# A change to a kernel

A Trainium2 kernel in Tile for eight cores. Each change is traced through the code before it is run; then its result is given, and at the end why.

## The reference

~~~python
import jax, jax.numpy as jnp
from jax import lax
import numpy as np
D_MODEL = 2048
BATCH = 1
SEQ = 256
DEPTH = 1
CHUNK = 64
CONV_WIDTH = 1024
CONV_K = 3
SGU_WIDTH = 1024
SGU_HEADS = 8
SGU_HEAD_DIM = SGU_WIDTH // SGU_HEADS
SGU_BLOCK = 128
N_BRANCH = 2
IN_COLS = 3 * CONV_WIDTH + 2 * SGU_WIDTH + N_BRANCH * D_MODEL
N_GROUPS = 4
EXPERTS_PER_GROUP = 4
N_EXPERTS = N_GROUPS * EXPERTS_PER_GROUP
TOP_K_INNER = 2
D_EXPERT = D_MODEL // 4
EPS = 1e-6
kernel_name = 'hybrid_shortconv_sgu_hiermoe_block'
def rms_norm(x, g):
    xf = x.astype(jnp.float32)
    y = xf * lax.rsqrt(jnp.mean(xf * xf, axis=-1, keepdims=True) + EPS)
    return (y * g.astype(jnp.float32)).astype(x.dtype)
def layer_norm(x, g, b):
    xf = x.astype(jnp.float32)
    mu = jnp.mean(xf, axis=-1, keepdims=True)
    xc = xf - mu
    y = xc * lax.rsqrt(jnp.mean(xc * xc, axis=-1, keepdims=True) + EPS)
    return (y * g.astype(jnp.float32) + b.astype(jnp.float32)).astype(x.dtype)
def causal_depthwise_conv(z, w):
    c = z.shape[-1]
    return lax.conv_general_dilated(
        z, w[:, None, :].astype(z.dtype), window_strides=(1,),
        padding=[(CONV_K - 1, 0)], dimension_numbers=('NWC', 'WIO', 'NWC'),
        feature_group_count=c)
def short_conv_mixer(b_gate, c_gate, h_in, conv_w):
    return b_gate * causal_depthwise_conv(c_gate * h_in, conv_w)
def spatial_gating_mixer(z, ln_g, ln_b, w_s, b_s):
    bsz, s, _ = z.shape
    z = jax.nn.gelu(z)
    u, v = jnp.split(z, 2, axis=-1)
    v = layer_norm(v, ln_g, ln_b)
    chunk_id = jnp.arange(SGU_BLOCK) // CHUNK
    mask = chunk_id[None, :] <= chunk_id[:, None]
    w = jnp.where(mask[None], w_s, jnp.zeros_like(w_s)).astype(v.dtype)
    vb = v.reshape(bsz, s // SGU_BLOCK, SGU_BLOCK, SGU_HEADS, SGU_HEAD_DIM)
    vm = jnp.einsum('hij,bnjhc->bnihc', w, vb) + b_s.T.astype(v.dtype)[:, :, None]
    return u * vm.reshape(bsz, s, SGU_WIDTH)
def hierarchical_moe(x, w_rg, b_rg, w_re, b_re, w_gate, w_up, w_down):
    bsz, s, d = x.shape
    t = x.reshape(-1, d)
    tf = t.astype(jnp.float32)
    p_group = jax.nn.softmax(tf @ w_rg.astype(jnp.float32) + b_rg.astype(jnp.float32), axis=-1)
    pg, g_idx = lax.top_k(p_group, 1)
    oh_g = jax.nn.one_hot(g_idx[:, 0], N_GROUPS, dtype=jnp.float32)
    exp_logits = (tf @ w_re.astype(jnp.float32) + b_re.astype(jnp.float32)).reshape(-1, N_GROUPS, EXPERTS_PER_GROUP)
    sel_logits = jnp.einsum('tg,tge->te', oh_g, exp_logits)
    pe, e_idx = lax.top_k(jax.nn.softmax(sel_logits, axis=-1), TOP_K_INNER)
    pe = pe / jnp.sum(pe, axis=-1, keepdims=True)
    w_inner = jnp.einsum('tk,tke->te', pe, jax.nn.one_hot(e_idx, EXPERTS_PER_GROUP, dtype=jnp.float32))
    gate = ((pg * oh_g)[:, :, None] * w_inner[:, None, :]).reshape(-1, N_EXPERTS).astype(x.dtype)
    hid = jax.nn.silu(jnp.einsum('td,edf->tef', t, w_gate)) * jnp.einsum('td,edf->tef', t, w_up)
    y = jnp.einsum('tef,efd->td', hid * gate[:, :, None], w_down)
    return y.reshape(bsz, s, d)
def setup_float32(seed: int = 0) -> dict:
    key = jax.random.key(0)
    ks = jax.random.split(key, 20)
    f32 = jnp.float32
    nrm = lambda k, shape, scale: jax.random.normal(k, shape, f32) * scale
    L = DEPTH
    return {
        'x': jax.random.normal(ks[0], (BATCH, SEQ, D_MODEL), f32),
        'norm_mix_g': 1.0 + nrm(ks[1], (L, D_MODEL), 0.02),
        'w_in': nrm(ks[2], (L, D_MODEL, IN_COLS), D_MODEL ** -0.5),
        'conv_w': nrm(ks[3], (L, CONV_K, CONV_WIDTH), CONV_K ** -0.5),
        'sgu_ln_g': 1.0 + nrm(ks[4], (L, SGU_WIDTH), 0.02),
        'sgu_ln_b': nrm(ks[5], (L, SGU_WIDTH), 0.02),
        'sgu_w_s': nrm(ks[6], (L, SGU_HEADS, SGU_BLOCK, SGU_BLOCK), SGU_BLOCK ** -0.5),
        'sgu_b_s': 1.0 + nrm(ks[7], (L, SGU_HEADS, SGU_BLOCK), 0.02),
        'w_up_conv': nrm(ks[8], (L, CONV_WIDTH, D_MODEL), CONV_WIDTH ** -0.5),
        'w_up_sgu': nrm(ks[9], (L, SGU_WIDTH, D_MODEL), SGU_WIDTH ** -0.5),
        'w_out': nrm(ks[10], (L, D_MODEL, D_MODEL), D_MODEL ** -0.5),
        'norm_ffn_g': 1.0 + nrm(ks[11], (L, D_MODEL), 0.02),
        'w_router_group': nrm(ks[12], (L, D_MODEL, N_GROUPS), D_MODEL ** -0.5),
        'b_router_group': nrm(ks[13], (L, N_GROUPS), 0.01),
        'w_router_expert': nrm(ks[14], (L, D_MODEL, N_EXPERTS), D_MODEL ** -0.5),
        'b_router_expert': nrm(ks[15], (L, N_EXPERTS), 0.01),
        'w_exp_gate': nrm(ks[16], (L, N_EXPERTS, D_MODEL, D_EXPERT), D_MODEL ** -0.5),
        'w_exp_up': nrm(ks[17], (L, N_EXPERTS, D_MODEL, D_EXPERT), D_MODEL ** -0.5),
        'w_exp_down': nrm(ks[18], (L, N_EXPERTS, D_EXPERT, D_MODEL), D_EXPERT ** -0.5),
        'norm_final_g': 1.0 + nrm(ks[19], (D_MODEL,), 0.02),
    }
def reference_float32(x, norm_mix_g, w_in, conv_w, sgu_ln_g, sgu_ln_b, sgu_w_s, sgu_b_s,
              w_up_conv, w_up_sgu, w_out, norm_ffn_g, w_router_group, b_router_group,
              w_router_expert, b_router_expert, w_exp_gate, w_exp_up, w_exp_down,
              norm_final_g):
    h = x
    splits = [CONV_WIDTH, 2 * CONV_WIDTH, 3 * CONV_WIDTH, 3 * CONV_WIDTH + 2 * SGU_WIDTH]
    for l in range(DEPTH):
        xn = rms_norm(h, norm_mix_g[l])
        proj = xn @ w_in[l]
        b_c, c_c, h_c, z_s, gate_logits = jnp.split(proj, splits, axis=-1)
        y_conv = short_conv_mixer(b_c, c_c, h_c, conv_w[l]) @ w_up_conv[l]
        y_sgu = spatial_gating_mixer(z_s, sgu_ln_g[l], sgu_ln_b[l], sgu_w_s[l], sgu_b_s[l]) @ w_up_sgu[l]
        g_conv, g_sgu = jnp.split(jax.nn.sigmoid(gate_logits), 2, axis=-1)
        h = h + (g_conv * y_conv + g_sgu * y_sgu) @ w_out[l]
        h = h + hierarchical_moe(rms_norm(h, norm_ffn_g[l]), w_router_group[l], b_router_group[l],
                                 w_router_expert[l], b_router_expert[l],
                                 w_exp_gate[l], w_exp_up[l], w_exp_down[l])
    return rms_norm(h, norm_final_g)
_drawn_inputs = setup_float32
def setup_float32(seed=0):
    import zlib
    import numpy as np
    out = dict(_drawn_inputs(seed))
    spreads = {}
    factors = {'sgu_ln_g': 8.0,
     'sgu_ln_b': 8.0,
     'sgu_b_s': 5.62,
     'norm_ffn_g': 3.001,
     'b_router_group': 8.0,
     'b_router_expert': 8.0,
     'norm_final_g': 2.91}
    for name, (base, spread) in spreads.items():
        noise = np.random.default_rng([zlib.crc32(name.encode()), seed]).standard_normal(out[name].shape)
        drawn = base * np.exp(spread * noise) if base else spread * noise
        out[name] = __import__('jax').numpy.asarray(drawn.astype(out[name].dtype))
    for name, factor in factors.items():
        out[name] = (out[name] * factor).astype(out[name].dtype)
    return out
def setup_inputs():
    return {k: jnp.asarray(v).astype(jnp.bfloat16) for k, v in setup_float32(0).items()}
def reference(**inputs):
    out = reference_float32(**{k: v.astype(jnp.float32) for k, v in inputs.items()})
    return jax.tree.map(lambda v: v.astype(jnp.bfloat16), out)
~~~

## The kernel

This version passes the check below. Lines that stand in the diff are not repeated here, as marked.

~~~python
import concourse.bass as bass
# ... lines 2 to 7 stand in the diff
AX = mybir.AxisListType
ALL = ("core_a", "core_b", "hbm")
GROUPS = [list(range(8))]
EPS = 1e-6
D = 2048
C = 64
WINDOW = 4
def input_shard_spec():
    return {
        "w_up_conv": (None, None, ALL),
        "w_up_sgu": (None, None, ALL),
        "w_out": (None, None, ALL),
        "norm_ffn_g": (None, ALL),
        "w_router_group": (None, ALL, None),
        "w_router_expert": (None, ALL, None),
        "w_exp_gate": (None, ALL, None, None),
        "w_exp_up": (None, ALL, None, None),
        "w_exp_down": (None, ALL, None, None),
        "norm_final_g": (ALL,),
    }
def kernel(tc, ins, outs):
    nc = tc.nc
    V, S, G, T, SP = nc.vector, nc.scalar, nc.gpsimd, nc.tensor, nc.sync
    out = outs[0]
    x = ins["x"][0]
    w_in = ins["w_in"][0]
    SYNC = mybir.DependencyInfo(mybir.DependencyClass.Sync, mybir.DependencyReason.DATA)
    from contextlib import ExitStack
    with ExitStack() as es:
        es.enter_context(nc.allow_non_contiguous_dma(reason="small parameters"))
        P1 = es.enter_context(tc.sbuf_pool(name="main", bufs=1))
        PS = es.enter_context(tc.psum_pool(name="ps", bufs=8))
        def sb(shape, dt, name, tag=None):
            return P1.tile(shape, dt, name=name, tag=tag or name)
        def bank(name, dt=F32):
            return PS.tile([128, 512] if dt == F32 else [128, 1024], dt, name=name, tag="bank")
        sp_pid = SP.partition_id()
        v_pid = V.partition_id()
        inflight = []
        def load(dst, src):
            i = SP.dma_start(out=dst, in_=src)
# ... lines 49 to 54 stand in the diff
        gmr = sb([16, 128], BF, "gmr")
        S.dma_start(out=gmr[:], in_=ins["norm_mix_g"][0].rearrange("(k p) -> k p", p=128))
        wsi = sb([128, 2, 128], BF, "wsi")
        S.dma_start(out=wsi[:], in_=ins["sgu_w_s"][0].rearrange("h i j -> i h j")[:, bass.ds(qa * 2, 2), :])
        lnb = sb([1, 256], BF, "lnb")
        S.dma_start(out=lnb[:], in_=ins["sgu_ln_b"][:, bass.ds(qa * 256, 256)])
        bsr = sb([1, 2, 128], BF, "bsr")
        S.dma_start(out=bsr[:], in_=ins["sgu_b_s"][:, bass.ds(qa * 2, 2), :])
        x_sb = sb([128, 2, D], BF, "x_sb")
        for hf in range(2):
            for blk in range(2):
                load(x_sb[:, blk, hf * 1024:hf * 1024 + 1024], x[blk * 128:(blk + 1) * 128, hf * 1024:hf * 1024 + 1024])
        w_pk = w_in.rearrange("(k p) c -> p k c", p=128)
        win = {}
        for nm, off in (("A", 1024 + t4 * 3072), ("B", 2048 + t4 * 1024), ("C", 0)):
# ... lines 70 to 82 stand in the diff
            wg_gate.append(t)
            for q in range(4):
                load(t[:, q * 4:q * 4 + 4, :], w_pk[:, q * 4:q * 4 + 4, bass.ds(sp_pid * 256 + off, 256)])
        wupc = sb([128, 8, 256], BF, "wupc")
        wups = sb([128, 8, 256], BF, "wups")
        for t, key in ((wups, "w_up_sgu"), (wupc, "w_up_conv")):
            for q in range(2):
                load(t[:, q * 4:q * 4 + 4, :], ins[key][0].rearrange("(k p) c -> p k c", p=128)[:, q * 4:q * 4 + 4, :])
        wout = sb([128, 16, 256], BF, "wout")
# ... lines 92 to 109 stand in the diff
                wexp[nm, e] = sb([128, 16, 512], BF, f"we_{nm}{e}")
            for q in range(8):
                for e in range(2):
                    load(wexp[nm, e][:, q * 2:q * 2 + 2, :],
                         ins[key][0, e].rearrange("(k p) f -> p k f", p=128)[:, q * 2:q * 2 + 2, :])
        dio = sb([128, 128], mybir.dt.int32, "dio")
        G.iota(dio[:], [[1, 128]], base=0, channel_multiplier=-1)
        diof = sb([128, 128], F32, "diof")
        V.tensor_copy(diof[:], dio[:])
        idf = sb([128, 128], F32, "idf")
# ... lines 120 to 125 stand in the diff
        V.memset(onesf[:], 1.0)
        onesb = sb([128, 128], BF, "onesb")
        V.memset(onesb[:], 1.0)
        io64i = sb([128, C], mybir.dt.int32, "io64i")
        G.iota(io64i[:], [[1, C]], base=1, channel_multiplier=0)
        io64 = sb([128, C], F32, "io64")
        V.tensor_copy(io64[:], io64i[:])
        mhalf = sb([128, 2], F32, "mhalf")
        V.memset(mhalf[:], -0.5)
        tie = sb([128, 4, 4], F32, "tie")
        V.memset(tie[:], 0.0)
        for e in range(1, 4):
            V.memset(tie[:, e, 0:e], 1.0)
        def rsqrt(dst, ssum, scale, n):
            t = sb([128, n], F32, dst.tensor.name + "_v")
# ... lines 141 to 150 stand in the diff
            replica_groups=GROUPS, sems=12,
            shared_outs=[st_l[:], ys_l[:], m_l[:], lg_l[:], o_l[:]]))
        semi = iter(cc.sems)
        def send(dst, src, pat="R p f -> S p R f", **kw):
            s = next(semi)
            kw = kw or dict(repeat=pat)
            inc = cc.remote_dma_broadcast_einops(dst, src, remote_sem=s, **kw)
            return lambda: cc.wait_inc(s, inc, acquire=[dst])
        gmix = sb([128, 16], F32, "gmix")
        pgm = bank("pgm", BF)
# ... lines 161 to 222 stand in the diff
                T.transpose(pvT[:, blk * 256 + cb * 128:blk * 256 + cb * 128 + 128],
                            vg[:, cb, blk * 128:blk * 128 + 128], idf[:])
        stt = sb([128, 12], F32, "stt")
# ... lines 226 to 235 stand in the diff
        pw = bank("pw", BF)
        pT = bank("pT")
        T.matmul(pT[:, 256:512], onesb[0:1, :], lnb[:], start=True, stop=True)
        S.copy(lnbb[:], pT[:, 256:512])
        for hd in range(2):
            T.transpose(pw[:, hd * 128:hd * 128 + 128], wsi[:, hd, :], idb[:])
        S.copy(WT[:].rearrange("p h i -> p (h i)"), pw[:, 0:256])
        G.memset(WT[64:128, :, 0:64], 0.0)
        for hd in range(2):
            hs = slice(hd * 128, hd * 128 + 128)
# ... lines 246 to 265 stand in the diff
        for blk in range(2):
            stb = sb([128, 4, 6], F32, f"stb{blk}")
# ... lines 268 to 308 stand in the diff
            for e in range(2):
                wd[e, f] = t[:, e]
                load(wd[e, f], ins["w_exp_down"][0, e].rearrange("(f p) c -> f p c", p=128)[f])
        rbf = sb([128, 20], F32, "rbf")
        G.tensor_copy(rbf[:], rb[:])
        gftf = sb([128, 2], F32, "gftf")
        G.tensor_copy(gftf[:], gft[:])
        wrf = sb([128, 2, 20], F32, "wrf")
        for j in range(2):
            G.tensor_scalar(wrf[:, j, :], wr[:, j, :], gftf[:, j:j + 1], None, OP.mult)
        got_ys()
        pup = {}
        for blk in range(2):
            for j, wt in ((1, wups), (0, wupc)):
                p = bank(f"pup{j}{blk}")
                pup[j, blk] = p
                for db in range(2):
# ... lines 326 to 332 stand in the diff
        pv3 = lambda p: p[:, 0:256].rearrange("p (d t) -> p d t", d=2)
        for blk in range(2):
            tb = slice(blk * 128, blk * 128 + 128)
            V.scalar_tensor_tensor(mb[:, blk], th[0][:, :, tb], 1.0, pv3(pup[1, blk]), OP.add, OP.mult)
            V.scalar_tensor_tensor(ma[:, blk], th[1][:, :, tb], 1.0, pv3(pup[0, blk]), OP.add, OP.mult)
            V.tensor_tensor(mT[:, blk], ma[:, blk], mb[:, blk], OP.add)
            got_m.append(send(m_l[:, blk].rearrange("p r d t -> p r (d t)"), mT[:, blk].rearrange("p d t -> p (d t)")))
        hres = sb([128, 2, 256], F32, "hres")
        hb = sb([128, 2, 256], BF, "hb")
        hT = sb([128, 2, 256], F32, "hT", "th1")
        sq = sb([128, 256], BF, "sq")
        lgp = sb([128, 2, 21], F32, "lgp")
        got_h = []
        plg = bank("plg")
        for blk in range(2):
            got_m[blk]()
# ... lines 349 to 356 stand in the diff
                T.transpose(pht[:, j * 128:j * 128 + 128], hres[:, blk, j * 128:j * 128 + 128], idf[:])
            S.copy(hT[:, blk, :], pht[:, 0:256])
            V.tensor_tensor(hb[:, blk, :], hres[:, blk, :], gffn[:], OP.mult)
            for j in range(2):
                T.matmul(plg[:, blk * 20:blk * 20 + 20], hT[:, blk, j * 128:j * 128 + 128], wrf[:, j, :],
                         start=j == 0, stop=j == 1)
            V.tensor_copy(lgp[:, blk, 0:20], plg[:, blk * 20:blk * 20 + 20])
            if blk == 0:
                got_h.append(send(h_l[:, 0], hb[:, 0, :]))
        got_lg = send(lg_l[:], lgp[:].rearrange("p b q -> p (b q)"))
        got_h.append(send(h_l[:, 1], hb[:, 1, :]))
        got_lg()
        lgs = sb([128, 2, 21], F32, "lgs")
        V.tensor_reduce(lgs[:].rearrange("p b q -> p (b q)"), lg_l[:].rearrange("p r q -> p q r"), AX.X, OP.add)
        rs2 = sb([128, 2], F32, "rs2")
        rsqrt(rs2[:], lgs[:, :, 20], 1.0 / D, 2)
        L = sb([128, 2, 20], F32, "L")
        V.tensor_tensor(L[:], lgs[:, :, 0:20], rs2[:].unsqueeze(2).to_broadcast([128, 2, 20]), OP.mult)
        V.tensor_tensor(L[:], L[:], rbf[:].unsqueeze(1).to_broadcast([128, 2, 20]), OP.add)
        L10 = L[:].rearrange("p b (g e) -> p (b g) e", e=4)
        mx = sb([128, 10], F32, "mx")
        V.tensor_reduce(mx[:], L10, AX.X, OP.max)
        E = sb([128, 2, 20], F32, "E")
        E10 = E[:].rearrange("p b (g e) -> p (b g) e", e=4)
        V.tensor_tensor(E10, L10, mx[:].unsqueeze(2).to_broadcast([128, 10, 4]), OP.subtract)
        S.activation(E[:], E[:], AF.Exp)
        GT = sb([128, 10, 4, 4], F32, "GT")
        EQ = sb([128, 10, 4, 4], F32, "EQ")
        Lp = L10.unsqueeze(2).to_broadcast([128, 10, 4, 4])
        Le = L10.unsqueeze(3).to_broadcast([128, 10, 4, 4])
        V.tensor_tensor(EQ[:], Lp, Le, OP.is_equal)
        V.tensor_tensor(EQ[:], EQ[:], tie[:].unsqueeze(1).to_broadcast([128, 10, 4, 4]), OP.mult)
        V.tensor_tensor(GT[:], Lp, Le, OP.is_gt)
        V.tensor_tensor(GT[:], GT[:], EQ[:], OP.add)
        rank = sb([128, 2, 5, 4], F32, "rank")
        V.tensor_reduce(rank[:].rearrange("p b g e -> p (b g) e"), GT[:], AX.X, OP.add)
        ohg = sb([128, 2, 4], F32, "ohg")
        V.tensor_scalar(ohg[:], rank[:, :, 0, :], 0.0, None, OP.is_equal)
        Ab = sb([128, 2, 4, 4], BF, "Ab")
        for blk in range(2):
            V.scalar_tensor_tensor(Ab[:, blk], rank[:, blk, 1:5, :], 1.5,
                                   ohg[:, blk].unsqueeze(2).to_broadcast([128, 4, 4]), OP.is_lt, OP.mult)
        A16 = Ab[:].rearrange("p b g e -> p b (g e)")
        pp = bank("pp")
        T.matmul(pp[:, 0:16], utri[:], A16[:, 0, :], start=True, stop=True)
        T.matmul(pp[:, 16:32], onesb[:], A16[:, 0, :], start=True, stop=False)
        T.matmul(pp[:, 16:32], utri[:], A16[:, 1, :], start=False, stop=True)
        pos = sb([128, 2, 16], F32, "pos")
        V.scalar_tensor_tensor(pos[:], pp[:, 0:32].rearrange("p (b e) -> p b e", b=2), 1.0, A16, OP.add, OP.mult)
        Pob = sb([128, 2, 2, C], BF, "Pob")
        poso = sb([128, 2, 2], F32, "poso")
# ... lines 408 to 414 stand in the diff
        got_h[1]()
        x2T = sb([128, 16, 2 * C], BF, "x2T", "wupc")
        for kg in range(4):
            pgt = bank("pgt")
            for k4 in range(4):
                k = kg * 4 + k4
                for blk in range(2):
                    T.matmul(pgt[:, k4 * 128:k4 * 128 + 128], h_l[:, blk, k // 2, (k % 2) * 128:(k % 2) * 128 + 128],
                             Pobf[:, blk, :], start=blk == 0, stop=blk == 1)
            if kg % 2:
                V.tensor_copy(x2T[:, kg * 4:kg * 4 + 4, :], pgt[:].rearrange("p (k s) -> p k s", k=4))
            else:
                S.copy(x2T[:, kg * 4:kg * 4 + 4, :], pgt[:].rearrange("p (k s) -> p k s", k=4))
        RW = sb([128, 2, 3], F32, "RW")
        ws = sb([128, 2], F32, "ws")
        pgs = sb([128, 2], F32, "pgs")
        V.tensor_reduce(pgs[:], E[:, :, 0:4], AX.X, OP.add)
        WE = sb([128, 2, 16], F32, "WE")
        V.tensor_tensor(WE[:], A16, E[:, :, 4:20], OP.mult)
        V.tensor_reduce(ws[:], WE[:], AX.X, OP.add)
        V.tensor_tensor(ws[:], ws[:], pgs[:], OP.mult)
        V.reciprocal(ws[:], ws[:])
        V.tensor_tensor(RW[:, :, 1:3], WE[:, :, bass.ds(v_pid * 2, 2)], ws[:].unsqueeze(2).to_broadcast([128, 2, 2]), OP.mult)
        V.tensor_copy(RW[:, :, 0], rs2[:])
        psl = bank("psl")
        for blk in range(2):
            T.matmul(psl[:, 0:3], Po[:, blk, :], RW[:, blk, :], start=blk == 0, stop=blk == 1)
        rss = sb([128, 3], F32, "rss")
        V.tensor_scalar(rss[:, 0:1], psl[:, 0:1], 0.5, None, OP.mult)
        V.tensor_tensor(rss[:, 1:2], rss[:, 0:1], psl[:, 0:1], OP.mult)
        for e in range(2):
            q = slice(e * 64, e * 64 + 64)
            V.tensor_tensor(rss[q, 2:3], rss[q, 1:2], psl[q, 1 + e:2 + e], OP.mult)
        Pall = sb([128, 2, 16, C], BF, "Pall", "win_g1")
        Gt = sb([128, 2, 8, 128], BF, "Gt", "xT")
        for blk in range(2):
            V.tensor_tensor(Pall[:, blk], io64[:].unsqueeze(1).to_broadcast([128, 16, C]),
                            pos[:, blk, :].unsqueeze(2).to_broadcast([128, 16, C]), OP.is_equal)
        pge = bank("pge")
        pue = bank("pue")
        for k in range(16):
            for e in range(2):
                T.matmul(pge[e * 64:e * 64 + 64, :], x2T[:, k, e * C:e * C + C], wexp["g", e][:, k, :],
                         start=k == 0, stop=k == 15)
# ... lines 459 to 465 stand in the diff
                         start=k == 0, stop=k == 15)
        for blk in range(2):
            pgT = bank("pgT", BF)
            for r in range(8):
# ... lines 470 to 476 stand in the diff
            phT = bank("phT", BF)
            for f in range(2):
                T.transpose(phT[:, f * 128:f * 128 + 128], hid[:, hf * 256 + f * 128:hf * 256 + f * 128 + 128], idb[:])
            (V.tensor_copy if hf else S.copy)(hidT[:, hf * 2:hf * 2 + 2, :], phT[:, 0:256].rearrange("p (f s) -> p f s", f=2))
        py = [bank(f"py{j}") for j in range(4)]
        def wcols(e, f, j):
            hf, rq = j // 2, j % 2
            return wd[e, f].rearrange("p (r h c) -> p r h c", r=8, h=2)[:, rq * 4:rq * 4 + 4, hf, :]
        for f in range(4):
            for j in range(4):
                for e in range(2):
                    T.matmul(py[j][e * 64:e * 64 + 64, :], hidT[:, f, e * 64:e * 64 + 64], wcols(e, f, j),
                             start=f == 0, stop=f == 3)
        yo = sb([128, 2, 8, 128], BF, "yo", "wups")
        got_y = []
        for hf in range(2):
            for rq in range(2):
                (V.tensor_copy if rq else S.copy)(
                    yo[:, hf, rq * 4:rq * 4 + 4, :], py[hf * 2 + rq][:].rearrange("p (r c) -> p r c", r=4))
            got_y.append(send(y_l[hf], yo[:, hf], rearrange="R P S F -> S P R F"))
        ob = sb([128, 2, 129], F32, "ob")
        hf_ = sb([128, 2, 256], F32, "hf_", "gl0")
        pacc = {}
        for hf in range(2):
            got_y[hf]()
            for blk in range(2):
                if hf == 0:
                    pacc[blk, 0] = bank(f"pacc{blk}0")
                    pacc[blk, 1] = bank(f"pacc{blk}1")
                for r in range(8):
                    T.matmul(pacc[blk, hf][:, 0:128], Gt[:, blk, r, :], y_l[hf][:, r, :], start=r == 0, stop=r == 7)
        got_o = []
        for blk in range(2):
            for hf in range(2):
                V.tensor_tensor(hf_[:, blk, hf * 128:hf * 128 + 128], pacc[blk, hf][:, 0:128],
                                hres[:, blk, hf * 128:hf * 128 + 128], OP.add)
            S.activation(sq[:], hf_[:, blk, :], AF.Square, accum_out=ob[:, blk, 128:129])
            V.tensor_tensor(ob[:, blk, 0:128].bitcast(BF), hf_[:, blk, :], gfin[:], OP.mult)
            got_o.append(send(o_l[:, blk], ob[:, blk, :]))
        fss = sb([128, 2], F32, "fss")
        rsf = [sb([128, 1], F32, f"rsf{blk}") for blk in range(2)]
        ofin = sb([128, 2, 8, 256], BF, "ofin", "we_g0")
        for blk in range(2):
            got_o[blk]()
            V.tensor_reduce(fss[:, blk:blk + 1], o_l[:, blk, :, 128:129].rearrange("p r o -> p (r o)"), AX.X, OP.add)
            rsqrt(rsf[blk][:], fss[:, blk:blk + 1], 1.0 / D, 1)
            V.tensor_scalar(ofin[:, blk, 0:5, :], o_l[:, blk, 0:5, 0:128].bitcast(BF), rsf[blk][:], None, OP.mult)
            S.activation(ofin[:, blk, 5:8, :], o_l[:, blk, 5:8, 0:128].bitcast(BF), AF.Copy, scale=rsf[blk][:])
            SP.dma_start(out=out[0, blk * 128:blk * 128 + 128, :].rearrange("p (r c) -> p r c", r=8), in_=ofin[:, blk])
~~~

## The check

Each version is built for the chip and then run in the instruction-level simulator with its race detector on. The run must end, and the outputs must be finite and agree with the reference within bounds. A version can fail by a data race, a semaphore race, a deadlock, NaN or inf, wrong values, a read of memory that it has not written, or a refusal by the build. The simulator fills memory that was never written with NaN and refuses most reads of bytes that still belong to an earlier tile. Tile gives a tile its slot at its first write; tiles of one tag take their slots in the order in which the code first writes them, while other ready work may be reordered; a deadlock over slots is found when the kernel is built. The race detector takes semaphore waits and drains, with what follows from them, as order. Queue order serves between TensorE's matmuls and transposes, except in the row-tile case below; on another engine it does not order a compute instruction's write after an earlier compute instruction's read, whatever the distance. It also counts as data races, when nothing orders them, two engines on one PSUM bank and 32-partition quadrant, reads included; two matmuls from different row tiles of one tiling mode into one bank and quadrant; and two Pool instructions in which different Q7 cores both read or both write the same 16 partitions, the cores being counted from each operand's start partition. A wait on an engine's compute instruction covers its earlier compute instructions. Most reads of SBUF or PSUM bytes last written under another tensor's name are refused, padding included.

## Change 1, to the kernel above

~~~diff
--- before.py
+++ after.py
@@ -2,6 +2,8 @@
 import concourse.tile as tile
 from concourse import mybir
 BF = mybir.dt.bfloat16
+F16 = mybir.dt.float16
+YSC = 2.0 ** -5
 F32 = mybir.dt.float32
 OP = mybir.AluOpType
 AF = mybir.ActivationFunctionType
@@ -49,6 +51,9 @@
             if len(inflight) >= WINDOW:
                 tc.add_manual_dep(i.ins, inflight[-WINDOW].ins.name, SYNC, reason="window")
             inflight.append(i)
+        warm = sb([128, 2], F32, "warm")
+        V.memset(warm[:], 0.0)
+        S.activation(warm[:, 1:2], warm[:, 0:1], AF.Gelu_apprx_tanh)
         q4 = sp_pid & 3
         t4 = sp_pid >> 2
         qa = S.partition_id() & 3
@@ -70,13 +75,6 @@
             win[nm] = sb([128, 16, 256], BF, "win_" + nm)
             for q in range(4):
                 load(win[nm][:, q * 4:q * 4 + 4, :], w_pk[:, q * 4:q * 4 + 4, bass.ds(q4 * 256 + off, 256)])
-            if nm == "A":
-                lng = sb([128, 2], BF, "lng")
-                SP.dma_start(out=lng[:], in_=ins["sgu_ln_g"][0].rearrange("(h c) -> c h", c=128)[:, bass.ds(q4 * 2, 2)])
-                cw = sb([128, 2, 3], BF, "cw")
-                for hd in range(2):
-                    SP.dma_start(out=cw[:, hd, :],
-                                 in_=ins["conv_w"][0].rearrange("k c -> c k")[bass.ds(q4 * 256 + hd * 128, 128), :])
         wg_gate = []
         for j, off in enumerate((7168, 5120)):
             t = sb([128, 16, 256], BF, f"win_g{j}")
@@ -92,18 +90,6 @@
         for q in range(4):
             load(wout[:, q * 4:q * 4 + 4, :],
                  ins["w_out"][0].rearrange("(k p) c -> p k c", p=128)[:, q * 4:q * 4 + 4, :])
-        gffn = sb([128, 256], BF, "gffn")
-        SP.dma_start(out=gffn[:], in_=ins["norm_ffn_g"][:, :].to_broadcast([128, 256]))
-        gft = sb([128, 2], BF, "gft")
-        SP.dma_start(out=gft[:], in_=ins["norm_ffn_g"][0].rearrange("(k p) -> p k", p=128))
-        wr = sb([128, 2, 20], BF, "wr")
-        SP.dma_start(out=wr[:, :, 0:4], in_=ins["w_router_group"][0].rearrange("(k p) g -> p k g", p=128))
-        SP.dma_start(out=wr[:, :, 4:20], in_=ins["w_router_expert"][0].rearrange("(k p) g -> p k g", p=128))
-        rb = sb([128, 20], BF, "rb")
-        SP.dma_start(out=rb[:, 0:4], in_=ins["b_router_group"][:, :].to_broadcast([128, 4]))
-        SP.dma_start(out=rb[:, 4:20], in_=ins["b_router_expert"][:, :].to_broadcast([128, 16]))
-        gfin = sb([128, 256], BF, "gfin")
-        SP.dma_start(out=gfin[:], in_=ins["norm_final_g"][:].unsqueeze(0).to_broadcast([128, 256]))
         wexp = {}
         for nm, key in (("g", "w_exp_gate"), ("u", "w_exp_up")):
             for e in range(2):
@@ -120,6 +106,8 @@
         V.tensor_scalar(idf[:], diof[:], 0.0, None, OP.is_equal)
         idb = sb([128, 128], BF, "idb")
         V.tensor_copy(idb[:], idf[:])
+        idh = sb([128, 128], F16, "idh")
+        V.tensor_copy(idh[:], idf[:])
         utri = sb([128, 128], BF, "utri")
         V.tensor_scalar(utri[:], diof[:], 0.0, None, OP.is_gt)
         onesf = sb([128, 128], F32, "onesf")
@@ -141,10 +129,10 @@
             G.tensor_scalar(t[:], ssum, scale, EPS, OP.mult, OP.add)
             G.tensor_tensor(dst, t[:], mhalf[:, 0:n], OP.pow)
         st_l = sb([128, 8, 12], F32, "st_l")
-        ys_l = sb([128, 8, 2, 256], BF, "ys_l")
-        m_l = sb([128, 2, 8, 2, 128], BF, "m_l")
+        ys_l = sb([128, 8, 2, 256], F16, "ys_l")
+        m_l = sb([128, 2, 8, 2, 128], F16, "m_l")
         lg_l = sb([128, 8, 42], F32, "lg_l")
-        y_l = [ys_l[:, 4 * j:4 * j + 2].rearrange("p a b c -> p (a b c)").rearrange("p (r c) -> p r c", r=8) for j in range(2)]
+        y_l = [ys_l[:, 4 * j:4 * j + 2].rearrange("p a b c -> p (a b c)").bitcast(BF).rearrange("p (r c) -> p r c", r=8) for j in range(2)]
         o_l = sb([128, 2, 8, 129], F32, "o_l")
         h_l = o_l[:].rearrange("p b r c -> p (b r c)")[:, 0:2048].bitcast(BF).rearrange("p (b r c) -> p b r c", b=2, r=8)
         cc = es.enter_context(tc.collective(
@@ -161,62 +149,68 @@
         T.transpose(pgm[:, 0:16], gmr[:], idb[0:16, 0:16])
         V.tensor_copy(gmix[:], pgm[:, 0:16])
         junk = sb([128, 1024], BF, "junk")
+        junk2 = sb([128, 1024], BF, "junk2", "hres")
         ssx = sb([128, 2, 2], F32, "ssx")
         ssx2 = sb([128, 2], F32, "ssx2")
         rs = sb([128, 2], F32, "rs")
+        xs = x_sb[:].bitcast(F16)
+        xo = sb([128, 2, 256], BF, "xo")
+        V.tensor_copy(xo[:], x_sb[:, :, bass.ds(v_pid * 256, 256)])
+        for hf in range(2):
+            cols = slice(hf * 1024, hf * 1024 + 1024)
+            S.activation(junk[:], x_sb[:, 0, cols], AF.Square, accum_out=ssx[:, 0, hf:hf + 1])
+            V.scalar_tensor_tensor(junk2[:], x_sb[:, 1, cols], 1.0, x_sb[:, 1, cols], OP.mult, OP.mult,
+                                   accum_out=ssx[:, 1, hf:hf + 1])
+        G.tensor_tensor(ssx2[:], ssx[:, :, 0], ssx[:, :, 1], OP.add)
+        rsqrt(rs[:], ssx2[:], 1.0 / D, 2)
         for hf in range(2):
             for blk in range(2):
-                S.activation(junk[:, 0:1024], x_sb[:, blk, hf * 1024:hf * 1024 + 1024], AF.Square,
-                             accum_out=ssx[:, blk, hf:hf + 1])
-        G.tensor_tensor(ssx2[:], ssx[:, :, 0], ssx[:, :, 1], OP.add)
-        rsqrt(rs[:], ssx2[:], 1.0 / D, 2)
-        xT = sb([128, 16, 256], BF, "xT")
+                cols = slice(hf * 1024, hf * 1024 + 1024)
+                V.tensor_scalar(xs[:, blk, cols], x_sb[:, blk, cols], rs[:, blk:blk + 1], None, OP.mult)
+        xT = sb([128, 16, 256], F16, "xT")
         for kg in range(4):
-            pt = bank("pt", BF)
+            pt = bank("pt", F16)
             for k4 in range(4):
                 k = kg * 4 + k4
                 for blk in range(2):
                     T.transpose(pt[:, k4 * 256 + blk * 128:k4 * 256 + blk * 128 + 128],
-                                x_sb[:, blk, k * 128:k * 128 + 128], idb[:])
-            if kg == 3:
+                                xs[:, blk, k * 128:k * 128 + 128], idh[:])
+            if kg % 2:
                 for k4 in range(4):
                     k = kg * 4 + k4
                     S.activation(xT[:, k, :], pt[:, k4 * 256:k4 * 256 + 256], AF.Copy, scale=gmix[:, k:k + 1])
             else:
                 V.tensor_tensor(xT[:, kg * 4:kg * 4 + 4, :], pt[:].rearrange("p (k t) -> p k t", k=4),
                                 gmix[:, kg * 4:kg * 4 + 4].unsqueeze(2).to_broadcast([128, 4, 256]), OP.mult)
+        lng = sb([128, 2], BF, "lng")
+        S.dma_start(out=lng[:], in_=ins["sgu_ln_g"][0].rearrange("(h c) -> c h", c=128)[:, bass.ds(qa * 2, 2)])
+        cw = sb([128, 2, 3], BF, "cw")
+        for hd in range(2):
+            S.dma_start(out=cw[:, hd, :],
+                         in_=ins["conv_w"][0].rearrange("k c -> c k")[bass.ds(qa * 256 + hd * 128, 128), :])
         tbl = sb([128, 8], F32, "tbl")
-        V.memset(tbl[:, 0:4], 1.0)
-        V.memset(tbl[:, 4:8], 0.0)
+        G.memset(tbl[:, 0:4], YSC)
+        G.memset(tbl[:, 4:8], 0.0)
         msk = sb([128, 2], F32, "msk")
         V.tensor_copy(msk[:, 0:1], tbl[:, bass.ds(v_pid, 1)])
-        V.tensor_scalar(msk[:, 1:2], msk[:, 0:1], -1.0, 1.0, OP.mult, OP.add)
-        dg = sb([128, 2, 128], F32, "dg")
-        pr = bank("pr")
-        for blk in range(2):
-            G.tensor_scalar(dg[:, blk, :], idf[:], rs[:, blk:blk + 1], None, OP.mult)
-            T.matmul(pr[:, blk * 128:blk * 128 + 128], onesf[:], dg[:, blk, :], start=True, stop=True)
-        R = sb([128, 256], F32, "R")
-        R2 = sb([128, 256], F32, "R2")
-        Rm = sb([128, 256], F32, "Rm")
-        S.copy(R[:], pr[:, 0:256])
-        G.tensor_tensor(R2[:], R[:], R[:], OP.mult)
-        G.tensor_scalar(Rm[:], R[:], msk[:, 0:1], None, OP.mult)
-        b2 = lambda t: t[:].unsqueeze(1).to_broadcast([128, 2, 256])
-        def proj(wt, name):
-            p = bank(name)
-            for cb in range(2):
-                for k in range(16):
-                    T.matmul(p[:, cb * 256:cb * 256 + 256], wt[:, k, cb * 128:cb * 128 + 128], xT[:, k, :],
-                             start=k == 0, stop=k == 15)
-            return p[:].rearrange("p (c t) -> p c t", c=2)
-        pA = proj(win["A"], "pA")
-        vR = sb([128, 2, 256], F32, "vR", "th0")
+        V.tensor_scalar(msk[:, 1:2], msk[:, 0:1], -1.0, YSC, OP.mult, OP.add)
+        lngf = sb([128, 2], F32, "lngf")
+        G.tensor_scalar(lngf[:], lng[:], msk[:, 1:2], None, OP.mult)
+        cwf = sb([128, 2, 3], F32, "cwf")
+        G.tensor_scalar(cwf[:], cw[:], msk[:, 0:1], None, OP.mult)
+        def proj(p, wt, cb):
+            for k in range(16):
+                T.matmul(p[:, cb * 256:cb * 256 + 256], wt[:, k, cb * 128:cb * 128 + 128], xT[:, k, :],
+                         start=k == 0, stop=k == 15)
+        fl = "p c t -> p (c t)"
+        pA, pB, pC = bank("pA"), bank("pB"), bank("pC")
+        proj(pA, win["A"], 0)
+        proj(pA, win["A"], 1)
         vg = sb([128, 2, 256], F32, "vg")
-        V.tensor_tensor(vR[:], pA, b2(R), OP.mult)
-        S.activation(vg[:], vR[:], AF.Gelu_apprx_tanh)
-        cA = sb([128, 2, 256], F32, "cA", "th1")
-        V.tensor_tensor(cA[:], pA, b2(R2), OP.mult)
+        S.activation(vg[:].rearrange(fl), pA[:], AF.Gelu_apprx_tanh)
+        cA = sb([128, 512], F32, "cA", "th1")
+        V.tensor_copy(cA[:], pA[:])
+        proj(pB, win["B"], 0)
         pvT = bank("pvT")
         for blk in range(2):
             for cb in range(2):
@@ -226,10 +220,7 @@
         for blk in range(2):
             V.bn_stats(stt[:, blk * 6:blk * 6 + 6], pvT[:, blk * 256:blk * 256 + 256])
         got_st = send(st_l[:], stt[:])
-        lngf = sb([128, 2], F32, "lngf")
-        G.tensor_scalar(lngf[:], lng[:], msk[:, 1:2], None, OP.mult)
-        cwf = sb([128, 2, 3], F32, "cwf")
-        G.tensor_copy(cwf[:], cw[:])
+        proj(pB, win["B"], 1)
         WT = sb([128, 2, 128], BF, "WT")
         Tm = sb([128, 2, 128], F32, "Tm")
         lnbb = sb([128, 256], BF, "lnbb")
@@ -246,20 +237,13 @@
             T.matmul(pT[:, hs], lnbb[:, hs], WT[:, hd, :], start=True, stop=False)
             T.matmul(pT[:, hs], onesb[0:1, :], bsr[:, hd, :], start=False, stop=True)
         S.activation(Tm[:].rearrange("p h i -> p (h i)"), pT[:, 0:256], AF.Copy, scale=msk[:, 1:2])
-        pB = proj(win["B"], "pB")
+        ug = sb([128, 2, 256], F32, "ug")
+        S.activation(ug[:].rearrange(fl), pB[:], AF.Gelu_apprx_tanh)
         z = sb([128, 2, 258], F32, "z")
         G.memset(z[:, :, 0:2], 0.0)
-        V.tensor_tensor(z[:, :, 2:258], pB, cA[:], OP.mult)
-        us = sb([128, 2, 256], F32, "us", "gl0")
-        V.tensor_tensor(us[:], pB, b2(R), OP.mult)
-        ug = sb([128, 2, 256], F32, "ug")
-        S.activation(ug[:], us[:], AF.Gelu_apprx_tanh)
-        cv = sb([128, 2, 256], F32, "cv")
-        for cb in range(2):
-            S.activation(cv[:, cb, :], z[:, cb, 0:256], AF.Copy, scale=cwf[:, cb, 0:1])
-            V.scalar_tensor_tensor(cv[:, cb, :], z[:, cb, 1:257], cwf[:, cb, 1:2], cv[:, cb, :], OP.mult, OP.add)
-            V.scalar_tensor_tensor(cv[:, cb, :], z[:, cb, 2:258], cwf[:, cb, 2:3], cv[:, cb, :], OP.mult, OP.add)
-        V.tensor_tensor(cv[:], cv[:], b2(Rm), OP.mult)
+        V.tensor_tensor(z[:, :, 2:258], pB[:].rearrange("p (c t) -> p c t", c=2),
+                        cA[:].rearrange("p (c t) -> p c t", c=2), OP.mult)
+        proj(pC, win["C"], 0)
         mv = sb([128, 2, 2], F32, "mv")
         rstd = sb([128, 2], F32, "rstd")
         got_st()
@@ -268,41 +252,60 @@
             V.tensor_copy(stb[:], st_l[:, 4:8, blk * 6:blk * 6 + 6])
             V.bn_aggr(mv[:, blk, :], stb[:].rearrange("p r s -> p (r s)"))
         rsqrt(rstd[:], mv[:, :, 1], 1.0, 2)
-        xh = sb([128, 2, 256], BF, "xh")
-        pm = bank("pm")
+        xh = sb([128, 2, 256], F16, "xh")
         for blk in range(2):
             V.tensor_scalar(xh[:, blk, :], pvT[:, blk * 256:blk * 256 + 256], mv[:, blk, 0:1], rstd[:, blk:blk + 1],
                             OP.subtract, OP.mult)
+        cv = sb([128, 2, 256], F32, "cv")
+        ugl = sb([128, 2, 256], F32, "ugl", "th0")
+        for cb in range(2):
+            S.activation(cv[:, cb, :], z[:, cb, 0:256], AF.Copy, scale=cwf[:, cb, 0:1])
+            S.activation(ugl[:, cb, :], ug[:, cb, :], AF.Copy, scale=lngf[:, cb:cb + 1])
+            V.scalar_tensor_tensor(cv[:, cb, :], z[:, cb, 1:257], cwf[:, cb, 1:2], cv[:, cb, :], OP.mult, OP.add)
+            V.scalar_tensor_tensor(cv[:, cb, :], z[:, cb, 2:258], cwf[:, cb, 2:3], cv[:, cb, :], OP.mult, OP.add)
+        tu = sb([128, 2, 2, 128], F32, "tu", "gl0")
+        V.tensor_tensor(tu[:], ug[:].rearrange("p h (b i) -> p h b i", b=2),
+                        Tm[:].unsqueeze(2).to_broadcast([128, 2, 2, 128]), OP.mult)
+        tuf = tu[:].rearrange("p h b i -> p (h b i)")
+        proj(pC, win["C"], 1)
+        V.tensor_tensor(cv[:].rearrange(fl), pC[:], cv[:].rearrange(fl), OP.mult)
+        V.tensor_tensor(tuf, tuf, cv[:].rearrange(fl), OP.add)
+        pgate = [bank(f"pgate{j}") for j in range(2)]
+        def gate(j, db):
+            for k in range(16):
+                T.matmul(pgate[j][:, db * 256:db * 256 + 256], wg_gate[j][:, k, db * 128:db * 128 + 128], xT[:, k, :],
+                         start=k == 0, stop=k == 15)
+        gate(0, 0)
+        pm = bank("pm")
+        for blk in range(2):
             for hd in range(2):
                 T.matmul(pm[:, hd * 256 + blk * 128:hd * 256 + blk * 128 + 128], xh[:, blk, hd * 128:hd * 128 + 128],
                          WT[:, hd, :], start=True, stop=True)
-        vm = sb([128, 2, 2, 128], F32, "vm", "gl1")
-        for hd in range(2):
-            V.scalar_tensor_tensor(vm[:, hd], pm[:, hd * 256:hd * 256 + 256].rearrange("p (b i) -> p b i", b=2),
-                                   lngf[:, hd:hd + 1], Tm[:, hd, :].unsqueeze(1).to_broadcast([128, 2, 128]),
-                                   OP.mult, OP.add)
-        vmf = vm[:].rearrange("p h b i -> p h (b i)")
-        V.tensor_tensor(ug[:], vmf, ug[:], OP.mult)
-        pC = proj(win["C"], "pC")
-        ys = sb([128, 2, 256], BF, "ys")
-        V.tensor_tensor(cv[:], pC, cv[:], OP.mult)
-        V.tensor_tensor(ys[:], cv[:], ug[:], OP.add)
+        ys = sb([128, 2, 256], F16, "ys")
+        V.tensor_tensor(ugl[:].rearrange(fl), pm[:], ugl[:].rearrange(fl), OP.mult)
+        V.tensor_tensor(ys[:].rearrange(fl), ugl[:].rearrange(fl), tuf, OP.add)
         got_ys = send(ys_l[:], ys[:], "R p a f -> S p R a f")
         th = []
-        for j in range(2):
-            pg_ = bank(f"pgate{j}")
-            for db in range(2):
-                for k in range(16):
-                    T.matmul(pg_[:, db * 256:db * 256 + 256], wg_gate[j][:, k, db * 128:db * 128 + 128], xT[:, k, :],
-                             start=k == 0, stop=k == 15)
-            gl = sb([128, 2, 256], F32, f"gl{j}")
-            V.tensor_tensor(gl[:], pg_[:].rearrange("p (d t) -> p d t", d=2),
-                            R[:].unsqueeze(1).to_broadcast([128, 2, 256]), OP.mult)
-            t = sb([128, 2, 256], F32, f"th{j}")
-            S.activation(t[:], gl[:], AF.Tanh, scale=0.5)
-            th.append(t)
+        for j, db in ((0, 1), (1, 0), (1, 1)):
+            gate(j, db)
+            if db:
+                t = sb([128, 2, 256], F32, f"th{j}")
+                S.activation(t[:].rearrange(fl), pgate[j][:], AF.Tanh, scale=0.5)
+                th.append(t)
         dume = sb([128, 1], F32, "dume")
         S.activation(dume[:], th[1][:, 0, 0:1], AF.Exp)
+        gffn = sb([128, 256], BF, "gffn")
+        S.dma_start(out=gffn[:], in_=ins["norm_ffn_g"][:, :].to_broadcast([128, 256]))
+        gft = sb([128, 2], BF, "gft")
+        S.dma_start(out=gft[:], in_=ins["norm_ffn_g"][0].rearrange("(k p) -> p k", p=128))
+        wr = sb([128, 2, 20], BF, "wr")
+        S.dma_start(out=wr[:, :, 0:4], in_=ins["w_router_group"][0].rearrange("(k p) g -> p k g", p=128))
+        S.dma_start(out=wr[:, :, 4:20], in_=ins["w_router_expert"][0].rearrange("(k p) g -> p k g", p=128))
+        rb = sb([128, 20], BF, "rb")
+        S.dma_start(out=rb[:, 0:4], in_=ins["b_router_group"][:, :].to_broadcast([128, 4]))
+        S.dma_start(out=rb[:, 4:20], in_=ins["b_router_expert"][:, :].to_broadcast([128, 16]))
+        gfin = sb([128, 256], BF, "gfin")
+        S.dma_start(out=gfin[:], in_=ins["norm_final_g"][:].unsqueeze(0).to_broadcast([128, 256]))
         wd = {}
         for f in range(4):
             t = sb([128, 2, D], BF, f"wd{f}", ("win_A", "win_B", "win_C", "win_g0")[f])
@@ -326,7 +329,7 @@
                     for k in range(8):
                         T.matmul(p[:, db * 128:db * 128 + 128], wt[:, k, db * 128:db * 128 + 128],
                                  ys_l[:, 4 * j + k // 2, k % 2, blk * 128:blk * 128 + 128], start=k == 0, stop=k == 7)
-        mT = sb([128, 2, 2, 128], BF, "mT")
+        mT = sb([128, 2, 2, 128], F16, "mT")
         ma = sb([128, 2, 2, 128], F32, "ma", "gl0")
         mb = sb([128, 2, 2, 128], F32, "mb", "gl1")
         got_m = []
@@ -349,8 +352,8 @@
             po = bank("po")
             for k in range(16):
                 T.matmul(po[:, 0:256], m_l[:, blk, k // 2, k % 2, :], wout[:, k, :], start=k == 0, stop=k == 15)
-            V.scalar_tensor_tensor(hres[:, blk, :], po[:, 0:256], 0.5,
-                                   x_sb[:, blk, bass.ds(v_pid * 256, 256)], OP.mult, OP.add)
+            V.scalar_tensor_tensor(hres[:, blk, :], po[:, 0:256], 0.5 / YSC,
+                                   xo[:, blk, :], OP.mult, OP.add)
             S.activation(sq[:], hres[:, blk, :], AF.Square, accum_out=lgp[:, blk, 20:21])
             pht = bank("pht")
             for j in range(2):
@@ -408,7 +411,7 @@
         V.tensor_copy(poso[:], pos[:, :, bass.ds(v_pid * 2, 2)])
         V.tensor_tensor(Pob[:], io64[:].unsqueeze(1).unsqueeze(1).to_broadcast([128, 2, 2, C]),
                         poso[:].unsqueeze(3).to_broadcast([128, 2, 2, C]), OP.is_equal)
-        Po = sb([128, 2, 2 * C], F32, "Po", "R2")
+        Po = sb([128, 2, 2 * C], F32, "Po")
         Pobf = Pob[:].rearrange("p b e s -> p b (e s)")
         G.tensor_copy(Po[:], Pobf)
         got_h[0]()
@@ -459,7 +462,7 @@
         tg = sb([128, 512], F32, "tg", "th0")
         S.activation(tg[:], pge[:], AF.Tanh, scale=rss[:, 0:1])
         V.scalar_tensor_tensor(tg[:], tg[:], 1.0, pge[:], OP.add, OP.mult)
-        hid = sb([128, 512], BF, "hid", "R")
+        hid = sb([128, 512], BF, "hid")
         for k in range(16):
             for e in range(2):
                 T.matmul(pue[e * 64:e * 64 + 64, :], x2T[:, k, e * C:e * C + C], wexp["u", e][:, k, :],
@@ -470,7 +473,7 @@
                 T.transpose(pgT[:, r * 128:r * 128 + 128],
                             Pall[:, blk, 2 * r:2 * r + 2, :].rearrange("p e s -> p (e s)"), idb[:])
             S.copy(Gt[:, blk], pgT[:].rearrange("p (r t) -> p r t", r=8))
-        hidT = sb([128, 4, 128], BF, "hidT", "Rm")
+        hidT = sb([128, 4, 128], BF, "hidT")
         for hf in range(2):
             cs2 = slice(hf * 256, hf * 256 + 256)
             V.scalar_tensor_tensor(hid[:, cs2], pue[:, cs2], rss[:, 2:3], tg[:, cs2], OP.mult, OP.mult)
~~~

### Trace

1. Hunks in order.
 - Adds `F16`, `YSC = 2**-5`.
 - Adds `warm` and a Gelu activation on it.
 - Moves the `lng` and `cw` loads from SP to S, indexed by `qa`.
 - Moves `gffn`, `gft`, `wr`, `rb`, `gfin` from SP to S, after `dume`.
 - Adds `idh` (F16 identity).
 - `ys_l` and `m_l` become F16; `y_l` gains a bitcast to BF.
 - Adds `junk2` (tag `hres`) and `xo`; `xs` is an F16 view of `x_sb`, scaled in place; `xT` and `pt` become F16.
 - `tbl` is filled by G with `YSC`; `cwf` and `lngf` take masks; `dg`, `pr`, `R`, `R2`, `Rm` go.
 - `proj` runs per half; `pA`, `pB`, `pC` are read directly; `vR`, `us`, `vm`, `gl0`, `gl1` tiles go; `ugl` (tag `th0`) and `tu` (tag `gl0`) come.
 - The gates run as four half groups around `pm`.
 - `mT` becomes F16; `hres` uses `0.5 / YSC` and `xo`.
 - `Po`, `hid`, `hidT` get their own tags.

2. Does any removed name survive? `R` was read in `pr`, `R2`, `Rm`, `b2` and the gates, all removed. `vmf` and `us` are gone with their readers. `Po`, `hid` and `hidT` named the tags `R2`, `R`, `Rm`; each now has its own. `lng` and `cw` use `qa`, a value on S, and are issued by `S.dma_start`, so the register is on the issuing engine. Closed.

3. `warm`: `V.memset(warm[:], 0.0)` writes both columns, S reads column 0 and writes column 1. Nothing unwritten is read.

4. `x_sb` in place. Readers of the original bytes are `xo` (V), the Square activations on block 0 (S) and `scalar_tensor_tensor` on block 1 (V). Then `V.tensor_scalar(xs[:, blk, cols], x_sb[:, blk, cols], rs...)` overwrites. Could a write pass a reader? The scale needs `rs`, which G forms from all four `ssx` columns, so every square is finished by data alone. `xo` is an earlier V read on the same tile, and a write after a read of one tile is a dependency that Tile records. Each half covers exactly its own bytes, 2-byte in and 2-byte out. The Trainium skill's vector-engine page warns of partial overlap in the two-port modes; here the ranges coincide, so each port reads the element whose place it writes. The tensor's name stays `x_sb`. The later residual reads `xo`, not the scaled bytes. Closed.

5. `ssx`: S writes `[:,0,0]`, `[:,0,1]`; V writes `[:,1,0]`, `[:,1,1]`. G adds `ssx[:,:,0]` and `ssx[:,:,1]`, giving both blocks over 2048 columns. `junk2` is 1024 × 2 = 2048 bytes and `hres` is 2 × 256 × 4 = 2048 bytes, one slot, `junk2` first written much earlier. That `accum_out` of `scalar_tensor_tensor` sums is what the code needs; the Trainium skill does not say how that op folds it.

6. Transposes: `pt` F16, `xs` F16, `idh` F16; output dtype equals input dtype and each 128-column run is even and aligned. `xT` is F16 while the weights are BF; `xh` F16 meets `WT` BF, and `m_l` F16 meets `wout` BF. Stationary and moving operands come from separate instructions, both 2-byte. No rule that separates F16 from BF is stated; a small doubt remains.

7. Algebra. Before, `pA*R2*pB`, conv, `*Rm*pC`. Now `xT` carries the rms factor, so `cA*pB` is already scaled and `pC` is too. Mask: `tbl[0:4]=YSC`, so pid 0 gives `msk0=1/32`, `msk1=-1/32+1/32=0`; pid 5 gives 0 and 1/32. Conv is masked through `cwf`. SGU: `ugl = ug*lng*msk1`, times `pm`, plus `ug*Tm` with `Tm` scaled by `msk1`. That is `u*(lng*pm + Tm)/32`. Layouts agree: `pm` column is hd*256+blk*128, `tu` is h, b, i. `th` is tanh of half the true logit. `ys`, `pup` and `mT` stay in units of 1/32, and `po*(0.5/YSC)=16*po` undoes both halves. The values remain far below the F16 limit and F16 has more mantissa bits than BF.

8. Collectives: `ys` and `ys_l` are F16, `mT` and `m_l` F16, `yo` and `y_l` BF through the bitcast. Byte counts are unchanged: `ys_l[:, 0:2]` is 1024 two-byte elements, viewed 8 × 128. The sends are still st, ys, two m, two h, lg, two y, two o: 11 of 12 semaphores. Closed.

9. PSUM. First writes run `pgm`, four `pt`, `pA`, `pB`, `pvT`, `pT`, `pw`, `pC`, `pgate0`, `pm`, `pgate1`. At `pm` the possible live ones include `pB`, `pvT`, `pT`, `pC`, `pgate0`, `pm`; none of these waits for a bank first written after `pm`. Is there a collision where S and V both read a bank? `pA` is read by Gelu on S and copy on V, `pB` by Gelu and the `z` product. The PSUM page counts two reads as a collision, but these are one tile each, and Tile's bank tracker serializes any same-bank pair of two engines within a tensor.

10. Accumulation flags. `proj(pB, .., 0)` ends its 16 matmuls before `proj(pB, .., 1)` starts; the second `start` clears bits, not data. The first half is complete, so nothing is lost. The same holds for `pC` and for `pgate0`, whose second half comes after `pm` in another bank.

11. Tags. `th0`: `ugl`, `th0`, `tg`. The Tanh of gate 0 must wait for `ys`'s input product on V, which needs `pm`, which precedes `gate(0,1)` in T's order. No cycle. `th1`: `cA`, `th1`, `hT`. `gl0`: `tu`, `ma`, `hf_`. `gl1`: `mb` alone. All first writes follow the order of last reads.

12. Pool. The `tbl` memsets use the same cores on disjoint columns, then `lngf` and `cwf` start at partition 0. `G.memset(WT[64:128...])` starts at 64, so cores 0 to 3 write partitions 64 to 127, which cores 4 to 7 write in neighbours such as `cwf` and the memset of `z`. Is the order weakened? After it, `Tm` on S waits for matmuls that read `WT`; `ug` follows `Tm` in S's code order; `z` on V waits for `ug` by the bank rule; `bn_aggr` follows and `rsqrt(rstd)` waits for it. That orders the later Pool work if the scheduler keeps this order. The pairs with `cwf` and the `z` memset have no wait visible in the text, and the unchanged text had the same neighbours. The printed lines do not settle it; it is a residual risk.

13. DMAs moved to S: each target's tile is fresh. `gffn` is read by V, `wr`, `rb` and `gft` by G, all later in the code. `lngf` and `cwf` read after their DMA by a tracked dependency. Space: `xo` adds 1024 bytes, `idh` 256, `dg` frees 1024, and the freed `R` tiles pay for the new tags. Growth is small.

14. Weighing: no certain fault is found. Riskiest new access is the in-place write of `xs` over `x_sb`; it is closed by `rs` depending on every square and by `xo` having taken the residual columns. Remaining doubts are the Pool core overlap at `WT`, the mixed 2-byte matmul dtypes and the fold of `accum_out`. The forecast is that the version passes.

Verdict before the run: it passes the check (chance of passing: 72 in 100).

### Result

The version passed the check.

## Why change 1 passed

A near version gave wrong values:

~~~text
AssertionError: relative error 3.816032e-02 > 2e-2
assert 0.03816031770463373 < 0.02
~~~

From that version to this one:

~~~diff
--- before.py
+++ after.py
@@ -3,4 +3,6 @@
 from concourse import mybir
 BF = mybir.dt.bfloat16
+F16 = mybir.dt.float16
+YSC = 2.0 ** -5
 F32 = mybir.dt.float32
 OP = mybir.AluOpType
@@ -105,4 +107,6 @@
         idb = sb([128, 128], BF, "idb")
         V.tensor_copy(idb[:], idf[:])
+        idh = sb([128, 128], F16, "idh")
+        V.tensor_copy(idh[:], idf[:])
         utri = sb([128, 128], BF, "utri")
         V.tensor_scalar(utri[:], diof[:], 0.0, None, OP.is_gt)
@@ -126,8 +130,8 @@
             G.tensor_tensor(dst, t[:], mhalf[:, 0:n], OP.pow)
         st_l = sb([128, 8, 12], F32, "st_l")
-        ys_l = sb([128, 8, 2, 256], BF, "ys_l")
-        m_l = sb([128, 2, 8, 2, 128], BF, "m_l")
+        ys_l = sb([128, 8, 2, 256], F16, "ys_l")
+        m_l = sb([128, 2, 8, 2, 128], F16, "m_l")
         lg_l = sb([128, 8, 42], F32, "lg_l")
-        y_l = [ys_l[:, 4 * j:4 * j + 2].rearrange("p a b c -> p (a b c)").rearrange("p (r c) -> p r c", r=8) for j in range(2)]
+        y_l = [ys_l[:, 4 * j:4 * j + 2].rearrange("p a b c -> p (a b c)").bitcast(BF).rearrange("p (r c) -> p r c", r=8) for j in range(2)]
         o_l = sb([128, 2, 8, 129], F32, "o_l")
         h_l = o_l[:].rearrange("p b r c -> p (b r c)")[:, 0:2048].bitcast(BF).rearrange("p (b r c) -> p b r c", b=2, r=8)
@@ -150,4 +154,5 @@
         ssx2 = sb([128, 2], F32, "ssx2")
         rs = sb([128, 2], F32, "rs")
+        xs = x_sb[:].bitcast(F16)
         xo = sb([128, 2, 256], BF, "xo")
         V.tensor_copy(xo[:], x_sb[:, :, bass.ds(v_pid * 256, 256)])
@@ -162,13 +167,13 @@
             for blk in range(2):
                 cols = slice(hf * 1024, hf * 1024 + 1024)
-                V.tensor_scalar(x_sb[:, blk, cols], x_sb[:, blk, cols], rs[:, blk:blk + 1], None, OP.mult)
-        xT = sb([128, 16, 256], BF, "xT")
+                V.tensor_scalar(xs[:, blk, cols], x_sb[:, blk, cols], rs[:, blk:blk + 1], None, OP.mult)
+        xT = sb([128, 16, 256], F16, "xT")
         for kg in range(4):
-            pt = bank("pt", BF)
+            pt = bank("pt", F16)
             for k4 in range(4):
                 k = kg * 4 + k4
                 for blk in range(2):
                     T.transpose(pt[:, k4 * 256 + blk * 128:k4 * 256 + blk * 128 + 128],
-                                x_sb[:, blk, k * 128:k * 128 + 128], idb[:])
+                                xs[:, blk, k * 128:k * 128 + 128], idh[:])
             if kg % 2:
                 for k4 in range(4):
@@ -185,9 +190,9 @@
                          in_=ins["conv_w"][0].rearrange("k c -> c k")[bass.ds(qa * 256 + hd * 128, 128), :])
         tbl = sb([128, 8], F32, "tbl")
-        G.memset(tbl[:, 0:4], 1.0)
+        G.memset(tbl[:, 0:4], YSC)
         G.memset(tbl[:, 4:8], 0.0)
         msk = sb([128, 2], F32, "msk")
         V.tensor_copy(msk[:, 0:1], tbl[:, bass.ds(v_pid, 1)])
-        V.tensor_scalar(msk[:, 1:2], msk[:, 0:1], -1.0, 1.0, OP.mult, OP.add)
+        V.tensor_scalar(msk[:, 1:2], msk[:, 0:1], -1.0, YSC, OP.mult, OP.add)
         lngf = sb([128, 2], F32, "lngf")
         G.tensor_scalar(lngf[:], lng[:], msk[:, 1:2], None, OP.mult)
@@ -248,5 +253,5 @@
             V.bn_aggr(mv[:, blk, :], stb[:].rearrange("p r s -> p (r s)"))
         rsqrt(rstd[:], mv[:, :, 1], 1.0, 2)
-        xh = sb([128, 2, 256], BF, "xh")
+        xh = sb([128, 2, 256], F16, "xh")
         for blk in range(2):
             V.tensor_scalar(xh[:, blk, :], pvT[:, blk * 256:blk * 256 + 256], mv[:, blk, 0:1], rstd[:, blk:blk + 1],
@@ -277,5 +282,5 @@
                 T.matmul(pm[:, hd * 256 + blk * 128:hd * 256 + blk * 128 + 128], xh[:, blk, hd * 128:hd * 128 + 128],
                          WT[:, hd, :], start=True, stop=True)
-        ys = sb([128, 2, 256], BF, "ys")
+        ys = sb([128, 2, 256], F16, "ys")
         V.tensor_tensor(ugl[:].rearrange(fl), pm[:], ugl[:].rearrange(fl), OP.mult)
         V.tensor_tensor(ys[:].rearrange(fl), ugl[:].rearrange(fl), tuf, OP.add)
@@ -325,5 +330,5 @@
                         T.matmul(p[:, db * 128:db * 128 + 128], wt[:, k, db * 128:db * 128 + 128],
                                  ys_l[:, 4 * j + k // 2, k % 2, blk * 128:blk * 128 + 128], start=k == 0, stop=k == 7)
-        mT = sb([128, 2, 2, 128], BF, "mT")
+        mT = sb([128, 2, 2, 128], F16, "mT")
         ma = sb([128, 2, 2, 128], F32, "ma", "gl0")
         mb = sb([128, 2, 2, 128], F32, "mb", "gl1")
@@ -348,5 +353,5 @@
             for k in range(16):
                 T.matmul(po[:, 0:256], m_l[:, blk, k // 2, k % 2, :], wout[:, k, :], start=k == 0, stop=k == 15)
-            V.scalar_tensor_tensor(hres[:, blk, :], po[:, 0:256], 0.5,
+            V.scalar_tensor_tensor(hres[:, blk, :], po[:, 0:256], 0.5 / YSC,
                                    xo[:, blk, :], OP.mult, OP.add)
             S.activation(sq[:], hres[:, blk, :], AF.Square, accum_out=lgp[:, blk, 20:21])
~~~

The easiest place to break was precision. The earlier kernel transposed the bf16 input as given and applied `rs` late, through `R`, in F32. This change scales before the projection, `V.tensor_scalar(xs[:, blk, cols], x_sb[:, blk, cols], rs[:, blk:blk + 1], None, OP.mult)`, so the normalised row is rounded once there and again in `xT`.

In the near version both roundings are bf16, as are those of `xh`, `ys` and `mT`. Its assertion, 3.816032e-02 against 2e-2, is a finite accuracy miss. The lines that differ widen those five roundings to F16 and add the `YSC` scaling with its inverse. A format with 11 significant bits instead of 8 rounds eight times finer; that is the deciding rule. It is general arithmetic, on no skill page.

The message does not name which rounding mattered. Likely it is the added one at `x_sb`, because the starting kernel passed with bf16 in `xT`, `xh`, `ys` and `mT`, protected there by the exact input and the F32 `R`. A flipped choice in the router's top-k is a likely amplifier, not run. `YSC` keeps `ys`, `pup` and `mT` at 1/32, giving F16 headroom; `0.5 / YSC` = 16 restores it. Whether range needed it is not run.

On a chip. No chip run of this version is shown, and a pass in the simulator leaves that open.

The trace in hindsight. The forecast was right. Step 7 decided it: it checked the masks, the 1/32 and the factor 16, and noted the finer mantissa. It never set the new early rounding of `x*rs` against the error bound, which is the real risk; step 14's "riskiest new access" treats only the order and overlap of that write.

Step 1, "`cwf` and `lngf` take masks": false for `lngf`, which already used `msk[:, 1:2]`; only `cwf` gains one. Step 2, "`R` was read in `pr`": false, since `S.copy(R[:], pr[:, 0:256])` makes `pr` the source of `R`; the finding that no removed name survives still holds. Step 11, "must wait for `ys`'s input product": the last read of `ugl` is the add that writes `ys`.

The simulator pass settles that the mixed F16/bf16 matmuls are accepted, that `accum_out` sums there, and that no Pool overlap was reported. Step 12's doubt is thereby answered for the schedule that was built, though the printed lines do not show what orders those pairs; steps 5 and 6 rested partly on a guess.

To carry over. When a normalising factor moves ahead of a matmul, count the roundings each value now takes and their mantissa widths. With a narrower-range 16-bit format, check that every scale put in is taken out.
